# A change to a kernel

A Trainium2 kernel in raw Bass. Each change is traced through the code before it is run; then its result is given, and at the end why.

## The inputs

From the reference program:

~~~python
D_MODEL = 1024
BATCH = 1
SEQ = 1024
DEPTH = 2
GRID_W = 64
CTX_LEN = 256
N_MIXERS = 4
N_A = (DEPTH + 3) // N_MIXERS
N_B = (DEPTH + 2) // N_MIXERS
N_C = (DEPTH + 1) // N_MIXERS
N_D = DEPTH // N_MIXERS
EPS = 1e-6
ROPE_THETA = 10000.0
Q_BLOCK = 128
D_RNN = 1280
RG_BLOCKS = 8
RG_BW = D_RNN // RG_BLOCKS
RG_CONV = 4
RG_CONV_LEFT = 2
RG_C = 8.0
NA_HEADS = 16
NA_DH = D_MODEL // NA_HEADS
NA_KR = 8
NA_KC = 16
GQA_HEADS = 16
GQA_KV = 4
GQA_GROUP = GQA_HEADS // GQA_KV
GQA_DH = D_MODEL // GQA_HEADS
DIFF_HEADS = 8
DIFF_DH = D_MODEL // (2 * DIFF_HEADS)
D_FF = 2816
FFN_CONV = 3
kernel_name = 'hybrid_interleaved_diffusion_trunk'
_drawn_inputs = setup_inputs
def setup_inputs(seed: int = 0) -> dict:
    key = jax.random.key(seed)
    ks = iter(jax.random.split(key, 40))
    f32 = jnp.float32
    D = D_MODEL
    def nrm(shape, scale):
        return jax.random.normal(next(ks), shape, f32) * scale
    def gain(shape):
        return 1.0 + nrm(shape, 0.05)
    u = jax.random.uniform(next(ks), (N_A, 2, D_RNN), f32, 0.9, 0.999)
    return {
        'x': nrm((BATCH, SEQ, D), 1.0),
        'c': nrm((BATCH, D), 1.0),
        'ctx': nrm((BATCH, CTX_LEN, D), 1.0),
        'c_ctx': nrm((D,), 1.0),
        'mod_w': nrm((DEPTH, D, 6 * D), 0.5 * D ** -0.5),
        'mod_b': nrm((DEPTH, 6 * D), 0.02),
        'norm1_g': gain((DEPTH, D)),
        'norm2_g': gain((DEPTH, D)),
        'rg_w_in': nrm((N_A, D, 2 * D_RNN), D ** -0.5),
        'rg_conv_w': nrm((N_A, RG_CONV, D_RNN), RG_CONV ** -0.5),
        'rg_conv_b': nrm((N_A, D_RNN), 0.02),
        'rg_wa': nrm((N_A, 2, RG_BLOCKS, RG_BW, RG_BW), RG_BW ** -0.5),
        'rg_ba': nrm((N_A, 2, D_RNN), 0.02),
        'rg_wx': nrm((N_A, 2, RG_BLOCKS, RG_BW, RG_BW), RG_BW ** -0.5),
        'rg_bx': nrm((N_A, 2, D_RNN), 0.02),
        'rg_lam': jnp.log(u) - jnp.log1p(-u),
        'rg_w_out': nrm((N_A, D_RNN, D), D_RNN ** -0.5),
        'na_w_in': nrm((N_B, D, 3 * D), D ** -0.5),
        'na_rpb': nrm((N_B, NA_HEADS, 2 * NA_KR - 1, 2 * NA_KC - 1), 0.1),
        'na_w_out': nrm((N_B, D, D), D ** -0.5),
        'gqa_w_in': nrm((N_C, D, (GQA_HEADS + 2 * GQA_KV) * GQA_DH), D ** -0.5),
        'gqa_q_norm': gain((N_C, GQA_DH)),
        'gqa_k_norm': gain((N_C, GQA_DH)),
        'gqa_w_out': nrm((N_C, GQA_HEADS * GQA_DH, D), (GQA_HEADS * GQA_DH) ** -0.5),
        'diff_w_in': nrm((N_D, D, 3 * D), D ** -0.5),
        'diff_lq1': nrm((N_D, DIFF_DH), 0.1),
        'diff_lk1': nrm((N_D, DIFF_DH), 0.1),
        'diff_lq2': nrm((N_D, DIFF_DH), 0.1),
        'diff_lk2': nrm((N_D, DIFF_DH), 0.1),
        'diff_subln_g': gain((N_D, 2 * DIFF_DH)),
        'diff_w_out': nrm((N_D, D, D), D ** -0.5),
        'ffn_w_up': nrm((DEPTH, D, 2 * D_FF), D ** -0.5),
        'ffn_conv_w': nrm((DEPTH, FFN_CONV, 2 * D_FF), FFN_CONV ** -0.5),
        'ffn_conv_b': nrm((DEPTH, 2 * D_FF), 0.02),
        'ffn_w_down': nrm((DEPTH, D_FF, D), D_FF ** -0.5),
        'final_g': gain((D,)),
    }
def setup_inputs(seed=0):
    import zlib
    import numpy as np
    out = dict(_drawn_inputs(seed))
    spreads = {}
    factors = {'norm2_g': 2.751,
     'rg_conv_b': 2.989,
     'rg_ba': 31.759,
     'rg_bx': 8.0,
     'na_rpb': 41.196,
     'ffn_conv_b': 7.325}
    for name, (base, spread) in spreads.items():
        noise = np.random.default_rng([zlib.crc32(name.encode()), seed]).standard_normal(out[name].shape)
        drawn = base * np.exp(spread * noise) if base else spread * noise
        out[name] = jnp.asarray(drawn.astype(out[name].dtype))
    for name, factor in factors.items():
        out[name] = (out[name] * factor).astype(out[name].dtype)
    return out
~~~

## The kernel

This version passes the check below. Parts that the changes do not touch are left out, as marked.

~~~python
from contextlib import ExitStack
import concourse.bass as bass
from concourse import mybir
F32 = mybir.dt.float32
F32R = mybir.dt.float32r
ALU = mybir.AluOpType
ACT = mybir.ActivationFunctionType
AX_X = mybir.AxisListType.X
ds = bass.ds
P = 128
D = 1024
SEQ = 1024
CTX = 256
TOK = SEQ + CTX
KD = D // P
D_RNN = 1280
KR = D_RNN // P
# ... lines 18 to 27 left out
QC = 16
NCB = GW // QC
# ... lines 30 to 35 left out
BANK = 512
SLOT = 3 * BANK
# ... lines 38 to 43 left out
def chunks(ntok):
    return [(c, min(BANK, ntok - c)) for c in range(0, ntok, BANK)]
# ... lines 46 to 57 left out
def prime(eng, *sems):
    for s, n in sems:
        eng.nop().then_inc(s, n)
# ... lines 61 to 65 left out
    def __init__(self, eng, sem, base=0):
        self.eng, self.sem, self.base, self.n = eng, sem, base, 0
# ... lines 68 to 73 left out
        self.nc, self.at = nc, at
# ... lines 75 to 83 left out
def build(nc, t, out):
# ... lines 85 to 89 left out
    def sem(name):
        phase_sems.append(nc.alloc_semaphore(name))
        return phase_sems[-1]
# ... lines 93 to 97 left out
    m.sem = sem
    m.xT = nc.dram_tensor("scratch_xT", [KD, P, TOK], F32).ap()
    m.yT = nc.dram_tensor("scratch_yT", [KR, P, TOK], F32).ap()
# ... lines 101 to 123 left out
    m.oT = [Plan(nc, ring_at + (2 + FIRST_PLACE[0]) % 3 * D * 4).put("oT0", [P, SEQ])]
    span = 3 * D * 4
    far = span - KR * P * 4
    m.oraw = [Plan(nc, ring_at + far * i).put(f"oraw{i}", [P, KR, P]) for i in range(2)]
    m.oH = [Plan(nc, ring_at + span + far * i).put(f"oH{i}", [P, KR, P], F32R) for i in range(2)]
    m.oL = [Plan(nc, ring_at + 2 * span + far * i).put(f"oL{i}", [P, KR, P], F32R) for i in range(2)]
    z_at = pl.at
    m.zH = pl.put("zH", [P, KD, TOK], F32R)
    m.zLraw = Plan(nc, pl.at).put("zLraw", [P, KD, TOK])
    m.zL = pl.put("zL", [P, KD, TOK], F32R)
# ... lines 134 to 168 left out
    m.S = w.put("S", [P, 2, 2, NCH * P])
# ... lines 170 to 198 left out
    w.at = max(w.at, arena + (KD + 2) * TOK * 4 + 4 * 13 * P * 4)
# ... lines 200 to 202 left out
    m.ps = es.enter_context(nc.psum_tensor("ps", [P, 8 * BANK], F32))
# ... lines 204 to 258 left out
    at = VEC_AT[name] + i
# ... lines 260 to 267 left out
        at = base + RG_BW * b + P
        sp.dma_start(dst[:, :, RB * b:RB * b + RB], w_in[:, :, at:at + RB]).then_inc(landed, 16)
def setup(nc, m):
    t, sem, ps = m.t, m.sem, m.ps
    NT = TOK // P
    x_in = [sem(f"su_x_in{i}") for i in range(NT)]
# ... lines 274 to 281 left out
    w_in_raw, w_high = sem("su_w_in_raw"), sem("su_w_high")
# ... lines 283 to 318 left out
    with nc.Block() as block:
# ... lines 320 to 394 left out
        def _(act):
# ... lines 396 to 398 left out
            nc.scalar.activation(m.vec[:, 0:P], ps[:, MISC:MISC + P], ACT.Copy).then_inc(vec_ready, 1)
# ... lines 400 to 402 left out
            for i in range(NT):
                act.wait_ge(x_in[i], 16)
                nc.scalar.activation(m.zLraw[:, :, :].rearrange("p k n -> p (k n)")[:, i * D:(i + 1) * D], m.xraw[:, i, :], ACT.Square, accum_out=m.root[:, i:i + 1]).then_inc(summed, 1)
            act.wait_ge(summed, NT)
# ... lines 407 to 416 left out
            for i, (c, n) in enumerate(chunks(TOK)):
                act.wait_ge(spread, i + 1)
                nc.scalar.activation(m.rstd1[:, c:c + n], ps[:, RSTD_BANK + c:RSTD_BANK + c + n], ACT.Copy).then_inc(rstd_ready, 1)
            act.wait_ge(w_in_raw, 16 * HALF)
            act.wait_ge(mod_used, KD - 3)
            for n in range(2):
                nc.scalar.activation(m.wH[:, n, :], m.wraw[:, n, :], ACT.Copy).then_inc(w_high, 1)
            act.wait_ge(vec_T, 2)
            nc.scalar.activation(m.vec[:, P:N_VEC], ps[:, VEC_BANK:VEC_BANK + N_VEC - P], ACT.Copy).then_inc(vec_ready, 1)
        @block.vector
        def _(dve):
# ... lines 428 to 437 left out
            nc.vector.tensor_tensor(m.diag[:, :, :], m.ident[:, :].unsqueeze(1).to_broadcast([P, NT, P]),
                                    m.root[:, :].unsqueeze(2).to_broadcast([P, NT, P]), ALU.mult).then_inc(diagonal, 1)
# ... lines 440 to 442 left out
            dve.wait_ge(res_ready, NT)
# ... lines 444 to 447 left out
            dve.wait_ge(w_high, 2)
# ... lines 449 to 477 left out
class Pieces:
    BANKS = (7, 6, 5)
    def __init__(self, nc, m, tag, l, which, ntok, ztmp):
        self.nc, self.m, self.l, self.which, self.ntok, self.ztmp = nc, m, l, which, ntok, ztmp
# ... lines 482 to 485 left out
        self.scaled, self.high, self.low = [m.sem(f"{tag}_{n}") for n in ("scaled", "high", "low")]
# ... lines 487 to 498 left out
        at, n = self.pieces[c]
# ... lines 500 to 507 left out
        at, n = self.pieces[c]
# ... lines 509 to 514 left out
        at, n = self.pieces[c]
# ... lines 516 to 534 left out
        at, n = self.pieces[c]
        return c, k, at, n, 0 if at < SEQ else 1
    def z_high(self, act, q):
        m = self.m
        c, k, at, n, s = self.place(q)
        act.wait_ge(self.scaled, q + 1)
        self.nc.scalar.activation(m.zH[:, k, at:at + n], self.ztmp[:, q % 2, 0:n], ACT.Identity,
                                  bias=m.mod[:, self.l, s, self.shift + k:self.shift + k + 1]).then_inc(self.high, 1)
    def z(self, dve, q):
# ... lines 544 to 551 left out
        if q > 0:
            c, k, at, n, s = self.place(q - 1)
            dve.wait_ge(self.high, q)
            nc.vector.scalar_tensor_tensor(out=m.zL[:, k, at:at + n], in0=self.ztmp[:, (q - 1) % 2, 0:n],
                                           scalar=m.mod[:, self.l, s, self.shift + k:self.shift + k + 1],
                                           in1=m.zH[:, k, at:at + n].bitcast(F32), op0=ALU.add, op1=ALU.subtract).then_inc(self.low, 1)
# ... lines 558 to 578 left out
def rglru(nc, m, nxt):
    t, sem, ps = m.t, m.sem, m.ps
# ... lines 581 to 585 left out
    w_high, w_ready = sem("rg_w_high"), sem("rg_w_ready")
# ... lines 587 to 590 left out
    dir_order, scans, summed, g_ready, y_ready, y_out = [sem("rg_" + n) for n in ("dir_order", "scans", "summed", "g_ready", "y_ready", "y_out")]
    mod_in, mod_used, mod_row, mod_T, mod_copied = [sem("rg_" + n) for n in ("mod_in", "mod_used", "mod_row", "mod_T", "mod_copied")]
    z_used, bias_made = sem("rg_z_used"), sem("rg_bias_made")
    y_product, y_high, last_y = [sem("rg_" + n) for n in ("y_product", "y_high", "last_y")]
# ... lines 595 to 678 left out
    def gpsimd(gp):
# ... lines 680 to 693 left out
        def whole(h, b):
# ... lines 695 to 697 left out
            elif tile(h, b) > 0:
                gp.wait_ge(y_ready, tile(h, b))
            nc.gpsimd.tensor_tensor(decay(b), xhigh(b).bitcast(F32), xlow(b).bitcast(F32), ALU.add).then_inc(whole_x, 1)
        def store(h, b):
            n = tile(h, b)
            gp.wait_ge(y_ready, n + 1)
            gp.dma_start(m.yT[n], m.GG[:, :]).then_inc(y_out, 16)
# ... lines 705 to 734 left out
    def tensor(pe):
# ... lines 736 to 756 left out
        for u, unit in enumerate(units):
# ... lines 758 to 764 left out
            if kind in "xg":
# ... lines 766 to 770 left out
                else:
                    product(nc, ps, s, TOK, lambda k: wH[:, k * P:(k + 1) * P], lambda k: wL[:, k * P:(k + 1) * P],
                            lambda k: m.zH[:, k, :], lambda k: m.zL[:, k, :], KD).then_inc(unit_done, 1)
# ... lines 774 to 798 left out
        at, n = PIECES[c]
# ... lines 800 to 802 left out
        k, at, n, s = place(q)
# ... lines 804 to 815 left out
    def z_high_part(act, q):
        k, at, n, s = place(q)
        z, gain, shift = z_terms(q)
        if q >= READY:
            act.wait_ge(z_mid_dve, q - READY // 2 + 1)
            nc.scalar.activation(m.zH[:, k, at:at + n], z, ACT.Identity, bias=shift).then_inc(z_high, 1)
# ... lines 822 to 826 left out
        nc.scalar.activation(m.zH[:, k, at:at + n], z, ACT.Copy).then_inc(z_high, 1)
    def z_low_part(dve, q):
        k, at, n, s = place(q)
        z, gain, shift = z_terms(q)
        dve.wait_ge(z_high, q + 1)
        if q < READY:
            nc.vector.tensor_tensor(m.zL[:, k, at:at + n], z, m.zH[:, k, at:at + n].bitcast(F32), ALU.subtract).then_inc(z_low, 1)
        else:
            nc.vector.scalar_tensor_tensor(out=m.zL[:, k, at:at + n], in0=z, scalar=shift, in1=m.zH[:, k, at:at + n].bitcast(F32),
                                           op0=ALU.add, op1=ALU.subtract).then_inc(z_low, 1)
    def scalar(act):
        def split(n):
# ... lines 839 to 844 left out
            if kind in "xg":
                nc.scalar.activation(m.wH[:, n % 3, :], m.wraw[:, n % 3, :], ACT.Copy).then_inc(w_high, 1)
            else:
                rows = P if kind == "main" else 3 * RB
                nc.scalar.activation(m.wH[0:rows, n % 3, 0:4 * RG_BW], m.wraw[0:rows, n % 3, 0:4 * RG_BW], ACT.Copy).then_inc(w_high, 1)
# ... lines 850 to 861 left out
        def high(h, j):
            act.wait_ge(x_conv, xn(h, j) + 1)
            nc.scalar.activation(xhigh(j), xbuf(j), ACT.Copy).then_inc(x_high, 1)
# ... lines 865 to 887 left out
        def rest(h, b):
            act.wait_ge(unit_done, U[("o", h, b)] + 1)
            if b == 0 and h > 0:
                act.wait_ge(y_ready, HALF * h)
# ... lines 892 to 927 left out
        def last_high(j):
            act.wait_ge(y_product, 1 if j < REM else 2)
            act.wait_ge(scans, chain_at(1, NB - 1, 1) + 1 if j < REM else chain_at(1, REM, 0) + 1)
            nc.scalar.activation(m.yH8[:, :] if j < REM else m.yH9[:, :], gate_out(1, j), ACT.Copy).then_inc(y_high, 1)
# ... lines 932 to 994 left out
    def vector(dve):
        to = Order(dve, taps_order)
        do = Order(dve, dir_order)
        def split(n):
# ... lines 999 to 1001 left out
            dve.wait_ge(w_high, n + 1 - MADE)
            kind = blocks[n][0]
            if kind in "xg":
                nc.vector.tensor_tensor(m.wL[:, s, :], m.wraw[:, s, :], m.wH[:, s, :].bitcast(F32), ALU.subtract).then_inc(w_ready, 1)
            elif kind == "main":
                nc.vector.tensor_tensor(m.wL[:, s, 0:4 * RG_BW], m.wraw[:, s, 0:4 * RG_BW], m.wH[:, s, 0:4 * RG_BW].bitcast(F32), ALU.subtract).then_inc(w_ready, 1)
            else:
                part = slice(2 * RB, 3 * RB)
                nc.vector.tensor_tensor(m.wH[part, s, 0:4 * RG_BW], m.wraw[part, s, 0:4 * RG_BW], m.wH[part, s, 0:4 * RG_BW].bitcast(F32),
                                        ALU.subtract).then_inc(w_ready, 1)
# ... lines 1012 to 1020 left out
        def low(h, j):
            dve.wait_ge(x_high, xn(h, j) + 1)
            nc.vector.tensor_tensor(xlow(j), xbuf(j), xhigh(j).bitcast(F32), ALU.subtract).then_inc(x_ready, 1)
# ... lines 1024 to 1050 left out
        def output(h, b):
# ... lines 1052 to 1054 left out
            nc.vector.tensor_tensor(y, sum_of(b), y, ALU.mult).then_inc(y_product if (h, b) in ((1, NB - 1), (1, REM)) else y_ready, 1)
            split(B[("g", h, b)] + 3)
        def last_low(j):
            dve.wait_ge(y_high, 1 if j < REM else 2)
            nc.vector.tensor_tensor(m.yL8[:, :] if j < REM else m.yL9[:, :], gate_out(1, j),
                                    (m.yH8 if j < REM else m.yH9)[:, :].bitcast(F32), ALU.subtract).then_inc(last_y, 1)
# ... lines 1061 to 1154 left out
    part.z_used, part.psum_free, part.unit_done, part.y_out, part.w_ready = z_used, psum_free, unit_done, y_out, w_ready
# ... lines 1156 to 1163 left out
def rg_out(nc, m, norm, nxt):
    sem, ps = m.sem, m.ps
    K = KR
    w = m.t["rg_w_out"][0]
    y_in = [sem(f"p0_y_in{k}") for k in range(KD)]
    y_high, y_low = sem("p0_y_high"), sem("p0_y_low")
    w_raw = [sem(f"p0_w_raw{i}") for i in range(3)]
    w_high, w_ready, unit_done = sem("p0_w_high"), sem("p0_w_ready"), sem("p0_unit_done")
# ... lines 1172 to 1175 left out
    part.w_ready, part.unit_done, part.piece_done = w_ready, unit_done, piece_done
# ... lines 1177 to 1181 left out
    def oraw(mt):
        return (m.oraw[0], m.o1raw, m.oraw[1])[PLACE[mt]][:, :, :]
    def oH(mt):
        return (m.oH[0], m.o1H, m.oH[1])[PLACE[mt]][:, :, :]
    def oL(mt):
# ... lines 1187 to 1191 left out
    def load_w(sp, mt):
        cols = slice(mt * P, (mt + 1) * P)
        dst = oraw(mt)
        landed = w_raw[PLACE[mt]]
        for h in range(2):
            wh = w[h * HALF * P:(h + 1) * HALF * P, cols].rearrange("(b c) n -> c b n", c=RG_BW)
            sp.dma_start(dst[:, h * HALF:h * HALF + HALF - 1, :], wh[0:P]).then_inc(landed, 16)
            for b in range(HALF - 1):
                sp.dma_start(dst[RB * b:RB * b + RB, h * HALF + HALF - 1, :], wh[P:RG_BW, b, :]).then_inc(landed, 16)
    def yH(k):
        return m.zH[:, k, :] if k < KD else (m.yH8, m.yH9)[k - KD][:, :]
    def yL(k):
        return m.zL[:, k, :] if k < KD else (m.yL8, m.yL9)[k - KD][:, :]
# ... lines 1205 to 1207 left out
        at, n = norm.pieces[c]
        return m.sq[:, LAST % 2, at:at + n]
    def sync(sp):
# ... lines 1211 to 1218 left out
        for k in range(KD):
# ... lines 1220 to 1223 left out
            sp.dma_start(m.zLraw[:, k, :], m.yT[k]).then_inc(y_in[k], 16)
# ... lines 1225 to 1233 left out
        for mt in range(5, KD):
            sp.wait_ge(w_ready, mt - 1)
            load_w(sp, mt)
    def w_high_of(act, mt):
        rg = part.prev
        act.wait_ge(w_raw[PLACE[mt]], 16 * W_DMAS * (PLACE[:mt].count(PLACE[mt]) + 1))
# ... lines 1240 to 1248 left out
        nc.scalar.activation(oH(mt), oraw(mt), ACT.Copy).then_inc(w_high, 1)
    def w_low_of(dve, mt):
        dve.wait_ge(w_high, (2, 1)[mt] if mt < 2 else mt + 1)
        nc.vector.tensor_tensor(oL(mt), oraw(mt), oH(mt).bitcast(F32), ALU.subtract).then_inc(w_ready, 1)
    def high(act, k):
        act.wait_ge(y_in[k], 16)
        nc.scalar.activation(yH(k), m.zLraw[:, k, :], ACT.Copy).then_inc(y_high, 1)
    def low(dve, k):
        dve.wait_ge(y_high, k + 1)
        nc.vector.tensor_tensor(yL(k), m.zLraw[:, k, :], yH(k).bitcast(F32), ALU.subtract).then_inc(y_low, 1)
# ... lines 1259 to 1274 left out
        for mt in range(5, KD):
# ... lines 1276 to 1293 left out
        for mt in range(KD - 1):
            norm.add(gp, mt + 1, 0, TOK, sq_of(mt), mt + 1)
        gp.wait_ge(part.prev.bias_made, 16 * GW)
    def tensor(pe):
# ... lines 1298 to 1328 left out
        for mt in range(TOGETHER, LAST):
            pe.wait_ge(w_ready, mt + 1)
            pe.wait_ge(added, FREED[mt] + 1)
            for c, n in chunks(TOK):
                for k in range(K):
# ... lines 1334 to 1337 left out
        for c, (at, n) in enumerate(norm.pieces):
            for k in range(K):
# ... lines 1340 to 1347 left out
    def vector(dve):
# ... lines 1349 to 1357 left out
        def last_add(c):
# ... lines 1359 to 1362 left out
            nc.vector.scalar_tensor_tensor(out=r, in0=ps[:, s * SLOT + at:s * SLOT + at + n], scalar=m.gate[:, 0 if at < SEQ else 1, LAST:LAST + 1], in1=r,
# ... lines 1364 to 1369 left out
        for mt in range(3, KD - 2):
# ... lines 1371 to 1385 left out
        last_add(2)
    part.w_high, part.w_low, part.high, part.low = w_high_of, w_low_of, high, low
    part.sync, part.scalar, part.gpsimd, part.tensor, part.vector = sync, scalar, gpsimd, tensor, vector
    return part
# ... lines 1390 to 1396 stand in the diff
    psum_free = [sem(tag + "psum_free0"), sem(tag + "psum_free1")]
    res_in = [sem(tag + f"res_in{k}") for k in range(KD)]
    piece_done, piece_added = sem(tag + "piece_done"), sem(tag + "piece_added")
    wv = w.rearrange("(k p) n -> p k n", p=P)
# ... lines 1401 to 1406 stand in the diff
    def yH(k):
# ... lines 1408 to 1426 stand in the diff
            sp.wait_ge(w_ready, mt - 1)
# ... lines 1428 to 1434 stand in the diff
        def square(mt):
            act.wait_ge(psum_free[mt % 2], mt // 2 + 1)
            if mt >= 2:
                act.wait_ge(norm.added, mt)
            norm.square(act, mt, 0, ntok, sq_of(mt))
        def last_square(c):
            act.wait_ge(piece_added, c + 1)
# ... lines 1442 to 1453 stand in the diff
        square(KD - 2)
        nxt.early_scalar(act)
        last_square(0)
        norm.root(act, 0)
# ... lines 1458 to 1461 left out
        if norm.n == 3:
            norm.root(act, 1)
            norm.z_high(act, 3)
            norm.z_high(act, 4)
# ... lines 1466 to 1471 stand in the diff
    def tensor(pe):
        def products(s, k, c, n, at, first, last):
            for i, (wt, r) in enumerate(((m.oH[s], yH(k)), (m.oH[s], yL(k)), (m.oL[s], yH(k)))):
                ins = nc.tensor.matmul(ps[:, s * SLOT + c:s * SLOT + c + n], wt[:, k, :], r[:, at:at + n],
                                       start=(first and i == 0), stop=(last and i == 2))
            return ins
        for mt in range(LAST):
            s = mt % 2
# ... lines 1480 to 1492 stand in the diff
        pe.wait_ge(psum_free[s], LAST // 2)
        for c, (at, n) in enumerate(norm.pieces):
            for k in range(K):
                if c == 1 and k == 4:
# ... lines 1497 to 1499 left out
                ins = products(s, k, c * BANK, n, at, k == 0, k == K - 1)
# ... lines 1501 to 1503 left out
    def vector(dve):
        def w_low(mt):
            s = mt % 2
            dve.wait_ge(w_high, mt + 1)
            nc.vector.tensor_tensor(m.oL[s][:, 0:K, :], m.oraw[s][:, 0:K, :], m.oH[s][:, 0:K, :].bitcast(F32), ALU.subtract).then_inc(w_ready, 1)
        def gate(g, mt):
            return m.mod[:, l, g, 2 * KD + mt:2 * KD + mt + 1]
        def add(mt):
# ... lines 1512 to 1514 left out
            for g, (a, b) in enumerate(segs(ntok)):
                r = m.res[:, mt, a:b]
                ins = nc.vector.scalar_tensor_tensor(out=r, in0=ps[:, s * SLOT + a:s * SLOT + b], scalar=gate(g, mt), in1=r, op0=ALU.mult, op1=ALU.add)
            ins.then_inc(psum_free[s], 1)
        def last_add(c):
            at, n = norm.pieces[c]
            s = LAST % 2
            dve.wait_ge(piece_done, c + 1)
            dve.wait_ge(res_in[LAST], 16)
# ... lines 1524 to 1535 stand in the diff
        add(KD - 2)
        nxt.early_vector(dve)
        last_add(0)
        norm.inverse(dve, 0)
# ... lines 1540 to 1551 left out
def ffn(nc, m, l, ntok, norm, tail, nxt):
    t, sem, ps = m.t, m.sem, m.ps
# ... lines 1554 to 1557 left out
    w_high, w_ready = sem(tag + "w_high"), sem(tag + "w_ready")
# ... lines 1559 to 1563 left out
    part.w_ready, part.unit_done, part.item_done, part.item_added = w_ready, unit_done, item_done, item_added
# ... lines 1565 to 1569 left out
    ns = len(segs(ntok))
# ... lines 1571 to 1578 left out
    banks = chunks(ntok)
    bank_free = sem(tag + "bank_free")
    LAST = (NG - 1, "v", 1)
    edge = [c + n for c, n in banks if c + n < SEQ]
    LATE = 5 if tail.n == 3 else 4
# ... lines 1584 to 1595 left out
        before = 2 if s == 0 else 1
# ... lines 1597 to 1631 left out
    def tensor(pe):
# ... lines 1633 to 1663 left out
        def group(part_, i, b0, u0, first):
            k = u = 0
            if with_mod and i in TURN_GROUPS:
                pe.wait_ge(mod_row, TURN_GROUPS.index(i) + 1)
# ... lines 1668 to 1673 left out
            for kind, j in part_[k:]:
                if kind != "d":
# ... lines 1676 to 1687 left out
                    product(nc, ps, s, ntok, lambda n: wH[:, n * P:(n + 1) * P], lambda n: wL[:, n * P:(n + 1) * P],
                            lambda n: m.zH[:, n, :], lambda n: m.zL[:, n, :], KD).then_inc(unit_done, 1)
# ... lines 1690 to 1749 left out
    def early_scalar(act):
        act.wait_ge(raw_in[0], 16)
        act.wait_ge(part.prev.unit_done, KD - 1)
        nc.scalar.activation(m.wH[:, place(0), :], m.wraw[:, place(0), :], ACT.Copy).then_inc(w_high, 1)
    def scalar(act):
        def split(first, i, u0, k, n=1):
            for k in range(k, k + n):
# ... lines 1757 to 1762 left out
                nc.scalar.activation(m.wH[:, place(s), :], m.wraw[:, place(s), :], ACT.Copy).then_inc(w_high, 1)
# ... lines 1764 to 1772 left out
        def group(part_, i, b0, u0, first):
# ... lines 1774 to 1776 left out
            for kind, j in part_:
                if kind != "d":
# ... lines 1779 to 1786 left out
                    nc.scalar.activation(dst[:, 0:ntok], src, ACT.Identity, scale=fcol(m, l, 1, col), bias=fcol(m, l, 3, col)).then_inc(mid, 1)
                    after(first, i, u0, k + 3)
                    if kind == "g":
                        act.wait_ge(g_conv, 2 * i + j + 1)
                        nc.scalar.activation(m.G[:, 0:ntok], m.G[:, 0:ntok], ACT.Silu).then_inc(silu_done, 1)
                    else:
                        act.wait_ge(h_full, 2 * i + j + 1)
                        nc.scalar.activation(m.hH[:, j, 0:ntok], m.V[:, 0:ntok], ACT.Copy).then_inc(h_high, 1)
# ... lines 1795 to 1801 left out
        def last_unit(src, done, col):
            def high(n, at, end):
                act.wait_ge(h_full, KF + n)
                nc.scalar.activation(m.hH[:, 1, at:end], m.V[:, at:end], ACT.Copy).then_inc(h_high, 1)
# ... lines 1806 to 1829 left out
        for mt in range(KD):
            square(0, mt)
        nxt.early_scalar(act)
        for mt in range(3):
            square(1, mt)
        tail.root(act, 0)
        for mt in range(3, KD):
# ... lines 1837 to 1848 left out
    def early_vector(dve):
        dve.wait_ge(w_high, 1)
        nc.vector.tensor_tensor(m.wL[:, place(0), :], m.wraw[:, place(0), :], m.wH[:, place(0), :].bitcast(F32), ALU.subtract).then_inc(w_ready, 1)
    def vector(dve):
        def split(first, i, b0, k, n=1):
            for k in range(k, k + n):
                s = slot(first, k)
                dve.wait_ge(w_high, b0 + k + 1)
                nc.vector.tensor_tensor(m.wL[:, place(s), :], m.wraw[:, place(s), :], m.wH[:, place(s), :].bitcast(F32), ALU.subtract).then_inc(w_ready, 1)
# ... lines 1858 to 1874 left out
        def group(part_, i, b0, u0, first):
# ... lines 1876 to 1879 left out
            for kind, j in part_:
                s = u % 2
                if kind != "d":
# ... lines 1883 to 1895 left out
                    if kind == "v":
                        dve.wait_ge(silu_done, 2 * i + j + 1)
                        nc.vector.tensor_tensor(dst, dst, m.G[:, 0:ntok], ALU.mult).then_inc(h_full, 1)
                    if not (part_ is BODY and (kind, j) == ("g", 0)):
                        after(first, i, b0, k + 3)
                    if with_mod and i in ROW_GROUPS and (kind, j) == ("g", 1):
                        dve.wait_ge(mod_used, KD * (ROW_GROUPS.index(i) + 1))
                        nc.vector.tensor_copy(m.modrow[:, :], ps[:, MACC:MACC + BANK]).then_inc(mod_row, 1)
                    if kind == "v":
                        dve.wait_ge(h_high, 2 * i + j + 1)
                        nc.vector.tensor_tensor(m.hL[:, j, 0:ntok], dst, m.hH[:, j, 0:ntok].bitcast(F32), ALU.subtract).then_inc(h_ready, 1)
# ... lines 1907 to 1956 left out
        def taps_by_bank(order, dst, col):
            for c, n in banks:
                for shift, w in ((-1, fcol(m, l, 0, col)), (1, fcol(m, l, 2, col))):
                    seg = 0 if c < SEQ else SEQ
                    end = min(SEQ, ntok) if c < SEQ else ntok
# ... lines 1962 to 1972 left out
        def add(c, mt):
# ... lines 1974 to 1977 left out
            g = 0 if at < SEQ else 1
# ... lines 1979 to 1990 left out
        for mt in range(KD):
            add(0, mt)
        for mt in range(4):
# ... lines 1994 to 2021 left out
    at = VEC_AT["ffn_conv_b"] + l * 2 * KF if row == 3 else VEC_AT["ffn_conv_w"] + (l * 3 + row) * 2 * KF
    return m.vec[:, ds(col + at, 1)]
def attention(nc, m, norm):
    t, sem, ps = m.t, m.sem, m.ps
# ... lines 2026 to 2028 left out
    w_high, w_ready = sem("na_w_high"), sem("na_w_ready")
    spilled, constants = sem("na_spilled"), sem("na_constants")
    kq_done, kq_high, kq_low = [sem("na_" + n) for n in ("kq_done", "kq_high", "kq_low")]
    v_block, v_done, v_act, v_dve, v_out = [sem("na_" + n) for n in ("v_block", "v_done", "v_act", "v_dve", "v_out")]
    v_in, ctx_in, bias_in = [sem(f"na_v_in{i}") for i in range(3)], [sem(f"na_ctx_in{i}") for i in range(2)], [sem(f"na_bias_in{i}") for i in range(2)]
# ... lines 2034 to 2039 stand in the diff
    w_in = t["na_w_in"][0].rearrange("(k p) n -> p k n", p=P)
    part = Bag()
    SCALE = DH ** -0.5
# ... lines 2043 to 2050 left out
    O_AT = 6 * BANK + 2 * P
    FILL_BANK = 7
    PIECES = [("k", 0, BANK), ("k", BANK, BANK), ("k", SEQ, CTX), ("q", 0, BANK), ("q", BANK, BANK)]
    FIRST_PIECES = [("k", 0, BANK, 0), ("q", 0, BANK, 3), ("k", BANK, BANK, 1), ("q", BANK, BANK, 4), ("k", SEQ, CTX, 2)]
# ... lines 2055 to 2060 stand in the diff
              [(1, 6, 5), (1, 7, 6), (1, 8, 7), (1, 9, 4)]]
    ITEMS = [item for items in ROUNDS for item in items]
    ROUND_AT = [0, 8, 16]
    ROUND_BLOCKS = [range(2, 6), range(6, 14), range(14, 18)]
    V_LAST = [blocks[-1] for blocks in ROUND_BLOCKS]
    N_FIRST = 18
    BLOCKS = N_FIRST + 2 * (NP - 1)
    LAST_BLOCK = 3 * KF
    LAST_UNIT = 2 * KF + KD * (KF // 2 - 1) + len(chunks(TOK)) - 1
    def where(g):
        i, it = divmod(g, NR)
        return i, it // 2, it % 2
# ... lines 2073 to 2077 left out
    def block_done(eng, n):
        if n < 2:
            eng.wait_ge(kq_done, PER)
        elif n in V_LAST:
            eng.wait_ge(v_done, (8, 16, 20)[V_LAST.index(n)])
        elif n < N_FIRST:
            eng.wait_ge(v_block, n - 1 - sum(q < n for q in V_LAST))
        else:
            j = (n - N_FIRST) // 2 + 1
            eng.wait_ge(kq_done, PER * j + (3 if (n - N_FIRST) % 2 == 0 else 5))
# ... lines 2088 to 2092 left out
    def sync(sp):
        def raw(n):
# ... lines 2095 to 2105 left out
            elif n in ROUND_BLOCKS[1]:
# ... lines 2107 to 2112 left out
        def bias(s):
            if s >= NP * NCB:
                return
            i, cb = divmod(s, NCB)
            if s >= 2:
                sp.wait_ge(s_biased, 4 * (s - 1))
            for h in range(2):
                for q in range(QR):
# ... lines 2121 to 2123 left out
                    src = m.biasT[2 * i:2 * i + 2, QC * cb:QC * cb + QC, dr:dr + NA_KR, :].rearrange("h q r c -> q h (r c)")
                    sp.dma_start(m.bias[QC * q:QC * q + QC, s % 2, h, :, at:at + NA_KR * KC], src).then_inc(bias_in[s % 2], 16)
        def values(s):
            if s >= NP * NCB:
                return
            i, cb = divmod(s, NCB)
            if s >= 3:
                sp.wait_ge(o_done, 2 * (s - 2))
            lat = m.vD[0:SEQ, P * i:P * i + P].rearrange("(u a c) f -> a c u f", a=4, c=GW)
            for a in range(4):
                sp.dma_start(m.v[KC * a:KC * a + KC, s % 3, :, :], lat[a, KC_AT[cb]:KC_AT[cb] + KC]).then_inc(v_in[s % 3], 16)
        def context(i):
            if i >= NP:
# ... lines 2137 to 2139 left out
            sp.dma_start(m.vctx[:, i % 2, :, :], m.vD[SEQ:TOK, P * i:P * i + P].rearrange("(u p) f -> p u f", p=P)).then_inc(ctx_in[i % 2], 16)
        def store_v(e):
            hf, tt, b = ITEMS[e]
            evacuated(sp, e)
            sp.dma_start(m.vD[P * tt:P * tt + P, hf * BANK:(hf + 1) * BANK], m.vstage[:, e % 8, :]).then_inc(v_out, 16)
# ... lines 2145 to 2150 stand in the diff
        for k in range(KD):
            sp.dma_start(m.xT[k][:, 0:SEQ], m.res[:, k, 0:SEQ]).then_inc(spilled, 16)
        for n in range(2, 5):
            raw(n)
# ... lines 2155 to 2177 left out
        for s in range(NP * NCB):
            i, cb = divmod(s, NCB)
            bias(s + 2)
            if cb == 0 and i > 0:
                store_o(i - 1)
            if s + 2 == NP // 2 * NCB:
                sp.wait_ge(v_out, 16 * 20)
# ... lines 2185 to 2196 stand in the diff
        gp.wait_ge(w_high, n + 1)
        b = place(n % 3)
        nc.gpsimd.tensor_tensor(m.wL[:, b, :], m.wraw[:, place(n % 2), :], m.wH[:, b, :].bitcast(F32), ALU.subtract).then_inc(w_ready, 1)
    def early_gpsimd(gp):
        pass
    def early_vector(dve):
        dve.wait_ge(w_high, 1)
        nc.vector.tensor_tensor(m.wL[:, place(0), :], m.wraw[:, place(0), :], m.wH[:, place(0), :].bitcast(F32), ALU.subtract).then_inc(w_ready, 1)
    def gpsimd(gp):
# ... lines 2206 to 2209 left out
        w_low(gp, 1)
        w_low(gp, 2)
# ... lines 2212 to 2214 left out
            nc.gpsimd.memset(m.bias[:, :, h, :, 0:LOCAL[h]], MASKED).then_inc(constants, 1)
            nc.gpsimd.memset(m.bias[:, :, h, :, LOCAL[h]:WIDTH[h]], 0.0).then_inc(constants, 1)
        for n in range(3, 20):
            w_low(gp, n)
# ... lines 2219 to 2225 stand in the diff
    def tensor(pe):
        def scores(g):
            i, cb, h = where(g)
            if g == 0:
# ... lines 2230 to 2233 left out
            pe.wait_ge(kq_low, PER * (i + 1))
            n, row = LOCAL[h], KEY_ROW[h]
            for j, (q, k) in enumerate(((m.qH, m.kH), (m.qH, m.kL), (m.qL, m.kH))):
                q, k = q[i % 2], k[i % 2]
                for where_ in ("local", "context"):
                    for hd in range(2):
                        p0, at = DH * hd, S_BANK[hd] * BANK
                        qs = q[p0:p0 + DH, (NCB * h + cb) * P:(NCB * h + cb + 1) * P]
                        if where_ == "local":
                            out = ps[:, at + BANK - n:at + BANK].rearrange("p (r c) -> p r c", c=KC)
                            ks = grid(k[p0:p0 + DH, 0:SEQ])[:, row:row + KEY_ROWS[h], KC_AT[cb]:KC_AT[cb] + KC]
                        else:
                            out = ps[:, at + BANK:at + BANK + CTX]
                            ks = k[p0:p0 + DH, SEQ:TOK]
# ... lines 2248 to 2271 left out
        def values(g):
            i, cb, h = where(g)
# ... lines 2274 to 2276 left out
            if h == 0:
                pe.wait_ge(v_in[s % 3], 64 * (s // 3 + 1))
                if cb == 0:
# ... lines 2280 to 2288 left out
        def fill(j, lo, hi):
            for x in range(lo, hi):
# ... lines 2291 to 2293 left out
                if k == 0:
# ... lines 2295 to 2298 left out
                    else:
                        pe.wait_ge(kq_low, PER * j + p)
# ... lines 2301 to 2304 left out
                if k == KD - 1:
                    ins.then_inc(kq_done, 1)
        def first_pair():
            for c, (at, n) in enumerate(norm.pieces):
                for u in range(2 if c < 2 else 1):
# ... lines 2310 to 2323 left out
                    ins.then_inc(kq_done, 1)
        def v_round(x, blocks):
            items, at = ROUNDS[x], ROUND_AT[x]
            per = 1 if x == 1 else 2
            for n in blocks:
                pe.wait_ge(w_ready, n + 1)
                for q in range(per):
                    k = per * (n - ROUND_BLOCKS[x][0]) + q
                    for e, (hf, tt, b) in enumerate(items):
                        if k == 0:
                            if x == 0 and b < 5:
                                pe.wait_ge(kq_low, [bank for _, _, _, bank in FIRST_PIECES].index(b) + 1)
# ... lines 2336 to 2339 left out
                        zH, zL = m.zH[:, k, tt * P:(tt + 1) * P], m.zL[:, k, tt * P:(tt + 1) * P]
# ... lines 2341 to 2353 left out
        for g in range(NT):
            i, it = divmod(g, NR)
# ... lines 2356 to 2368 left out
        values(NT - 1)
    def split(act, n):
# ... lines 2371 to 2375 left out
        elif n < 3:
# ... lines 2377 to 2379 left out
        nc.scalar.activation(m.wH[:, place(n % 3), :], m.wraw[:, place(n % 2), :], ACT.Copy).then_inc(w_high, 1)
    def early_scalar(act):
        split(act, 0)
    def piece(j, p):
        kind, at, n, b = FIRST_PIECES[p] if j == 0 else (*PIECES[p], FILL_BANK)
        high, low = ((m.kH, m.kL) if kind == "k" else (m.qH, m.qL))
        high, low, src = high[j % 2][:, at:at + n], low[j % 2][:, at:at + n], ps[:, b * BANK:b * BANK + n]
        if kind == "q":
            high, low = [x.rearrange("p (b r c) -> p r b c", b=NCB, c=QC) for x in (high, low)]
            src = src.rearrange("p (r b c) -> p r b c", b=NCB, c=QC)
        return kind, high, low, src
    def scalar(act):
# ... lines 2392 to 2396 left out
        def turned(g):
            act.wait_ge(t_done, 3 * g + 1)
            nc.scalar.activation(m.pT[:, 0, 0:MAIN, :].rearrange("p c q -> p (c q)"), ps[:, T_BANK[0] * BANK:(T_BANK[0] + 1) * BANK], ACT.Copy).then_inc(pT_act, 1)
            act.wait_ge(t_done, 3 * g + 3)
            nc.scalar.activation(m.pT[:, :, MAIN, :], ps[:, REST_AT:REST_AT + 2 * P].rearrange("p (h q) -> p h q", h=2), ACT.Copy).then_inc(pT_act, 1)
        def high(j, p):
            kind, dst, _, src = piece(j, p)
            act.wait_ge(kq_done, PER * j + p + 1)
            if (j, p) == (1, 0):
                act.wait_ge(v_out, 16 * len(ITEMS))
            nc.scalar.activation(dst, src, ACT.Copy, scale=SCALE if kind == "k" else 1.0).then_inc(kq_high, 1)
        def v_copy(x):
            for e in range(ROUND_AT[x], ROUND_AT[x] + len(ROUNDS[x]), 2):
# ... lines 2410 to 2413 left out
                nc.scalar.activation(m.vstage[:, e % 8, :], ps[:, b * BANK:(b + 1) * BANK], ACT.Copy).then_inc(v_act, 1)
# ... lines 2415 to 2424 left out
        for p in range(PER):
            high(0, p)
# ... lines 2427 to 2439 left out
        for g in range(NT):
            i, it = divmod(g, NR)
            if g + 1 < NT:
                exp(g + 1, 0)
# ... lines 2444 to 2451 stand in the diff
    def vector(dve):
        def bias_and_max(g, hd):
            i, cb, h = where(g)
            s = g // 2
# ... lines 2456 to 2471 left out
        def out(g):
            i, cb, h = where(g)
            dve.wait_ge(o_done, g + 1)
            if g % NR == 0 and i >= 2:
                dve.wait_ge(o_out, 16 * (i - 1))
            nc.vector.tensor_copy(grid(m.oT[i % 2][:, :])[:, QR * h:QR * h + QR, QC * cb:QC * cb + QC],
                                  ps[:, O_AT:O_AT + P].rearrange("p (r c) -> p r c", c=QC)).then_inc(o_ready, 1)
        def low(j, p):
            kind, high, dst, src = piece(j, p)
            dve.wait_ge(kq_high, PER * j + p + 1)
            if kind == "k":
                nc.vector.scalar_tensor_tensor(out=dst, in0=src, scalar=SCALE, in1=high.bitcast(F32), op0=ALU.mult, op1=ALU.subtract).then_inc(kq_low, 1)
            else:
                nc.vector.tensor_tensor(dst, src, high.bitcast(F32), ALU.subtract).then_inc(kq_low, 1)
# ... lines 2486 to 2498 left out
        for p in range(PER):
# ... lines 2500 to 2506 left out
        for g in range(NT):
            i, it = divmod(g, NR)
            if g + 1 < NT:
                bias_and_max(g + 1, 0)
                bias_and_max(g + 1, 1)
            if it in FINISHED_AT and i + 1 < NP:
                low(i + 1, FINISHED_AT[it])
            if g >= 1:
                out(g - 1)
# ... lines 2516 to 2521 stand in the diff
    return part
def final(nc, m, norm):
    ps = m.ps
    normed, turned, low_half, high_half, stored = [m.sem("fin_" + n) for n in ("normed", "turned", "low_half", "high_half", "stored")]
    part = Bag()
    NT = SEQ // P
    PER = BANK // P
# ... lines 2529 to 2534 left out
        at, n = norm.pieces[c]
# ... lines 2536 to 2540 left out
    def sync(sp):
        for i in range(NT):
# ... lines 2543 to 2545 left out
        sp.wait_ge(stored, 16 * NT)
# ... lines 2547 to 2550 left out
    def tensor(pe):
        def turn(i):
            pe.wait_ge(normed, KD * (i // PER + 1))
# ... lines 2554 to 2564 left out
        for i in range(1, NT):
            turn(i)
    def scalar(act):
        norm.root(act, 1)
        for i in range(NT):
            act.wait_ge(turned, i + 1)
            nc.scalar.activation(m.outT[:, i, 0:BANK], ps[:, half(i):half(i) + BANK], ACT.Copy).then_inc(low_half, 1)
    def vector(dve):
# ... lines 2573 to 2578 left out
        for i in range(PER):
# ... lines 2580 to 2582 left out
        for i in range(PER, NT):
# ... lines 2584 to 2587 left out
_INS = ['x', 'c', 'ctx', 'c_ctx', 'mod_w', 'mod_b', 'norm1_g', 'norm2_g',
        'rg_w_in', 'rg_conv_w', 'rg_conv_b', 'rg_wa', 'rg_ba', 'rg_wx', 'rg_bx', 'rg_lam', 'rg_w_out',
        'na_w_in', 'na_rpb', 'na_w_out', 'ffn_w_up', 'ffn_conv_w', 'ffn_conv_b', 'ffn_w_down', 'final_g']
# ... lines 2591 to 2607 left out
~~~

## The check

Each version is built for the chip and then run in the instruction-level simulator with its race detector on. The run must end, and the outputs must be finite and agree with the reference within bounds. A version can fail by a data race, a semaphore race, a deadlock, NaN or inf, wrong values, a read of memory that it has not written, or a refusal by the build. The simulator fills memory that was never written with NaN and refuses most reads of bytes that still belong to an earlier tile. The race detector takes semaphore waits and drains, with what follows from them, as order. Queue order serves between TensorE's matmuls and transposes, except in the row-tile case below; on another engine it does not order a compute instruction's write after an earlier compute instruction's read, whatever the distance. It also counts as data races, when nothing orders them, two engines on one PSUM bank and 32-partition quadrant, reads included; two matmuls from different row tiles of one tiling mode into one bank and quadrant; and two Pool instructions in which different Q7 cores both read or both write the same 16 partitions, the cores being counted from each operand's start partition. A wait on an engine's compute instruction covers its earlier compute instructions. Most reads of SBUF or PSUM bytes last written under another tensor's name are refused, padding included.

## Change 1, to the kernel above

~~~diff
--- before.py
+++ after.py
@@ -1390,7 +1390,6 @@
 def project(nc, m, l, w, K, ntok, norm, nxt):
     sem, ps = m.sem, m.ps
     tag = f"p{l}_"
-    y_in = [sem(tag + f"y_in{k}") for k in range(K)]
     y_high, y_ready = sem(tag + "y_high"), sem(tag + "y_ready")
     w_raw = [sem(tag + "w_raw0"), sem(tag + "w_raw1")]
     w_high, w_ready, unit_done = sem(tag + "w_high"), sem(tag + "w_ready"), sem(tag + "unit_done")
@@ -1401,6 +1400,7 @@
     part = Bag()
     part.w_ready, part.unit_done, part.piece_done = w_ready, unit_done, piece_done
     LAST = KD - 1
+    LATE = [(K - 1, 0)] + [(k, BANK) for k in range(K)]
     def load_w(sp, mt):
         cols = slice(mt * P, (mt + 1) * P)
         sp.dma_start(m.oraw[mt % 2][:, 0:K, :], wv[:, :, cols]).then_inc(w_raw[mt % 2], 16)
@@ -1408,19 +1408,15 @@
         return m.zH[:, k, :]
     def yL(k):
         return m.zL[:, k, :]
-    def yraw(k):
-        return m.zLraw[:, k, 0:ntok]
+    def yraw(k, at):
+        return m.oT[1][:, at:at + BANK] if k == K - 1 else m.zLraw[:, k, at:at + BANK]
     def sq_of(mt):
         return m.sq[:, mt % 2, 0:ntok]
     def last_sq(c):
         at, n = norm.pieces[c]
         return m.sq[:, LAST % 2, at:at + n]
     def sync(sp):
-        load_w(sp, 0)
-        for k in range(K):
-            sp.dma_start(yraw(k), m.yT[k][:, 0:ntok]).then_inc(y_in[k], 16)
-            if k == 2:
-                load_w(sp, 1)
+        load_w(sp, 1)
         for k in range(KD):
             sp.dma_start(m.res[:, k, 0:ntok], m.xT[k][:, 0:ntok]).then_inc(res_in[k], 16)
         for mt in range(2, KD):
@@ -1428,7 +1424,7 @@
             load_w(sp, mt)
     def scalar(act):
         def high(mt):
-            act.wait_ge(w_raw[mt % 2], 16 * (mt // 2 + 1))
+            act.wait_ge(w_raw[mt % 2], 16 * ((mt + 1) // 2))
             if mt >= 2:
                 act.wait_ge(unit_done, mt - 1)
             nc.scalar.activation(m.oH[mt % 2][:, 0:K, :], m.oraw[mt % 2][:, 0:K, :], ACT.Copy).then_inc(w_high, 1)
@@ -1442,12 +1438,10 @@
             if c == 0:
                 act.wait_ge(norm.added, LAST)
             norm.square(act, LAST, *norm.pieces[c], last_sq(c))
-        high(0)
-        for k in range(K):
-            if k == 4:
-                high(1)
-            act.wait_ge(y_in[k], 16)
-            nc.scalar.activation(yH(k)[:, 0:ntok], yraw(k), ACT.Copy).then_inc(y_high, 1)
+        prime(act, (w_high, 1))
+        for k, at in LATE:
+            nc.scalar.activation(yH(k)[:, at:at + BANK], yraw(k, at), ACT.Copy).then_inc(y_high, 1)
+        high(1)
         for mt in range(2, KD):
             high(mt)
             square(mt - 2)
@@ -1466,6 +1460,7 @@
             norm.z_high(act, 5)
             last_square(2)
     def gpsimd(gp):
+        gp.wait_ge(y_ready, len(LATE))
         norm.clear(gp)
         for mt in range(KD - 1):
             norm.add(gp, mt + 1, 0, ntok, sq_of(mt), mt + 1)
@@ -1480,13 +1475,11 @@
             pe.wait_ge(w_ready, mt + 1)
             if mt >= 2:
                 pe.wait_ge(psum_free[s], mt // 2)
-            for k in range(K):
-                if mt == 0:
-                    pe.wait_ge(y_ready, k + 1)
-                for i, (wt, r) in enumerate(((m.oH[s], yH(k)), (m.oH[s], yL(k)), (m.oL[s], yH(k)))):
-                    for c, n in chunks(ntok):
-                        ins = nc.tensor.matmul(ps[:, s * SLOT + c:s * SLOT + c + n], wt[:, k, :], r[:, c:c + n],
-                                               start=(k == 0 and i == 0), stop=(k == K - 1 and i == 2))
+            for c, n in chunks(ntok):
+                for k in range(K):
+                    if mt == 0 and (k, c) in LATE:
+                        pe.wait_ge(y_ready, LATE.index((k, c)) + 1)
+                    ins = products(s, k, c, n, c, k == 0, k == K - 1)
             ins.then_inc(unit_done, 1)
         s = LAST % 2
         pe.wait_ge(w_ready, LAST + 1)
@@ -1524,12 +1517,11 @@
             r = m.res[:, LAST, at:at + n]
             nc.vector.scalar_tensor_tensor(out=r, in0=ps[:, s * SLOT + at:s * SLOT + at + n], scalar=gate(0 if at < SEQ else 1, LAST), in1=r,
                                            op0=ALU.mult, op1=ALU.add).then_inc(piece_added, 1)
-        w_low(0)
-        for k in range(K):
-            if k == 4:
-                w_low(1)
-            dve.wait_ge(y_high, k + 1)
-            nc.vector.tensor_tensor(yL(k)[:, 0:ntok], yraw(k), yH(k)[:, 0:ntok].bitcast(F32), ALU.subtract).then_inc(y_ready, 1)
+        prime(dve, (w_ready, 1))
+        for x, (k, at) in enumerate(LATE):
+            dve.wait_ge(y_high, x + 1)
+            nc.vector.tensor_tensor(yL(k)[:, at:at + BANK], yraw(k, at), yH(k)[:, at:at + BANK].bitcast(F32), ALU.subtract).then_inc(y_ready, 1)
+        w_low(1)
         for mt in range(KD - 2):
             add(mt)
             w_low(mt + 2)
@@ -2034,6 +2026,8 @@
     s_done, s_biased, exp_done, recip = [sem("na_" + n) for n in ("s_done", "s_biased", "exp_done", "recip")]
     scaled = [sem("na_scaled0"), sem("na_scaled1")]
     t_done, pT_act, pT_dve, o_done, o_ready, o_out = [sem("na_" + n) for n in ("t_done", "pT_act", "pT_dve", "o_done", "o_ready", "o_out")]
+    y_in, y_high = [sem(f"na_y_in{k}") for k in range(KD - 1)], sem("na_y_high")
+    out_raw, out_high = sem("na_out_raw"), sem("na_out_high")
     NP = KD
     NR = 2 * NCB
     NT = NP * NR
@@ -2055,6 +2049,7 @@
     PER = len(PIECES)
     CUTS = [(2, 4), (8, 9), (11, 14), (16, 20), (24, 26), (28, 30), (32, 35), (40, 40)]
     FINISHED_AT = {0: 0, 2: 1, 3: 2, 5: 3, 6: 4}
+    SPLIT_AT = [(), (0,), (1,), (2,), (3,), (4,), (5, 6), ()]
     V_BANKS = (5, 6, 7, 0, 3, 1, 4, 2)
     ROUNDS = [[(0, tt, b) for tt, b in enumerate(V_BANKS)],
               [(0, 8, 5), (0, 9, 6)] + [(1, tt, b) for tt, b in enumerate(V_BANKS[2:])],
@@ -2145,6 +2140,8 @@
         def store_o(i):
             sp.wait_ge(o_ready, NR * (i + 1))
             sp.dma_start(m.yT[i][:, 0:SEQ], m.oT[i % 2][:, :]).then_inc(o_out, 16)
+        def reload(k):
+            sp.dma_start(m.zLraw[:, k, 0:SEQ], m.yT[k][:, 0:SEQ]).then_inc(y_in[k], 16)
         raw(0)
         raw(1)
         sp.wait_ge(part.prev.item_added, 2 * KD)
@@ -2185,12 +2182,19 @@
             values(s + 2)
             if cb == 0:
                 context(i + 1)
+                if i == NP - 1:
+                    sp.wait_ge(kq_done, PER * NP)
+                    for k in range(NP - 2):
+                        reload(k)
+            elif cb == 1 and i == NP - 1:
+                sp.wait_ge(o_out, 16 * (NP - 1))
+                reload(NP - 2)
+                sp.dma_start(m.oraw[0][:, 0:KD, :], t["na_w_out"][0].rearrange("(k p) n -> p k n", p=P)[:, :, 0:P]).then_inc(out_raw, 16)
             elif cb == 2:
                 raw(22 + 2 * i)
             elif cb == 3:
                 raw(23 + 2 * i)
-        store_o(NP - 1)
-        sp.wait_ge(o_out, 16 * NP)
+        sp.wait_ge(o_out, 16 * (NP - 1))
     def w_low(gp, n):
         if n >= BLOCKS:
             return
@@ -2219,7 +2223,11 @@
         for g in range(NT):
             i, it = divmod(g, NR)
             scale(g)
-            if it == 1:
+            if i == NP - 1:
+                for k in SPLIT_AT[it]:
+                    gp.wait_ge(y_high, k + 1)
+                    nc.gpsimd.tensor_tensor(m.zL[:, k, 0:BANK], m.zLraw[:, k, 0:BANK], m.zH[:, k, 0:BANK].bitcast(F32), ALU.subtract)
+            elif it == 1:
                 w_low(gp, 20 + 2 * i)
             elif it == 4:
                 w_low(gp, 21 + 2 * i)
@@ -2444,8 +2452,15 @@
                 exp(g + 1, 1)
             if it in FINISHED_AT and i + 1 < NP:
                 high(i + 1, FINISHED_AT[it])
+            if g == NT - 1:
+                act.wait_ge(out_raw, 16)
+                nc.scalar.activation(m.oH[0][:, 0:KD, :], m.oraw[0][:, 0:KD, :], ACT.Copy).then_inc(out_high, 1)
             turned(g)
-            if it == 1:
+            if i == NP - 1:
+                for k in SPLIT_AT[it]:
+                    act.wait_ge(y_in[k], 16)
+                    nc.scalar.activation(m.zH[:, k, 0:BANK], m.zLraw[:, k, 0:BANK], ACT.Copy).then_inc(y_high, 1)
+            elif it == 1:
                 split(act, 20 + 2 * i)
             elif it == 4:
                 split(act, 21 + 2 * i)
@@ -2516,6 +2531,8 @@
             turned(g)
             if g + 1 < NT:
                 inverse(g + 1)
+        dve.wait_ge(out_high, 1)
+        nc.vector.tensor_tensor(m.oL[0][:, 0:KD, :], m.oraw[0][:, 0:KD, :], m.oH[0][:, 0:KD, :].bitcast(F32), ALU.subtract)
         out(NT - 1)
     part.early_scalar, part.early_gpsimd, part.early_vector = early_scalar, early_gpsimd, early_vector
     part.sync, part.scalar, part.gpsimd, part.tensor, part.vector = sync, scalar, gpsimd, tensor, vector
~~~

### Trace

1. The diff, hunk by hunk.
- `project`: its `y_in` list goes. `LATE = [(K-1,0)] + [(k,BANK) ...]` gives nine half-row pieces. `yraw(k, at)` reads `m.oT[1]` for k=7, else `zLraw`.
- `project.sync`: the loads of weight block 0 and of `yT` go. `load_w(sp, 1)` comes first.
- `project.scalar`: the `w_raw` target becomes `16*((mt+1)//2)`. `prime(act,(w_high,1))` replaces `high(0)`, and nine copies replace eight.
- `project.gpsimd`: waits for `y_ready` 9 before `norm.clear`.
- `project.tensor`: bank loop outside, k inside, with waits only for pieces in LATE.
- `project.vector`: primes `w_ready`, makes nine low halves, then `w_low(1)`.
- `attention`: new `na_y_in0..6`, `na_y_high`, `na_out_raw`, `na_out_high` and `SPLIT_AT`.
- `attention.sync`: `reload(0..5)` at s=28, `reload(6)` and a load of `oraw[0]` at s=29. The last `store_o(7)` goes, and the closing wait becomes 16*7.
- Pool, ACT and DVE in attention: split rows 0..6 of bank 0, and split the first output weight block into `oH[0]`, `oL[0]`.

2. Weight counts in `project`. mt=1: `w_raw[1]` ≥ 16, first load. mt=2: `w_raw[0]` ≥ 16, and block 2 is now the first load on that semaphore. mt=3: 32 on `w_raw[1]`. mt=7: 64, the fourth load there. `prime` supplies count 1 of `w_high` and `w_ready`, so `w_low(1)` waits for 2 and PE mt=0 waits for 1. The sums agree.

3. PE, first block. Bank 0, k=0..6: no wait; k=7: `LATE.index((7,0))+1` = 1. Bank 512, k=0: wait 2; k=7: wait 9. Each bank opens with `k == 0` and closes with `k == K - 1`, so each accumulation group owns its bank. Pieces in LATE plus rows 0..6 of bank 0 cover all 16 halves.

4. Do rows 0..6 of `zL`, `oL[0]` and `oT[1]` reach `project` in order? The Pool split and the DVE `oL[0]` subtraction carry no increment, and ACT reads `oT[1]` without a wait. That rests on what separates attention from `project`; the lines that join phases are left out. The printed design (semaphores collected per phase, old `load_w(sp,0)` issued with no wait) fits a barrier there, but no printed line proves it, so no finding is taken from this.

5. Names and aliases. `zLraw` and `zL` are the same bytes. `reload(k)` writes 1024 columns as `zLraw`; Pool overwrites columns 0:512 as `zL`; `project` reads columns 512:1024 as `zLraw`, last written under that name. For k=7 the source is `oT[1]`, since pair 7 has 7%2 = 1. Each read finds its own name. Pool operands are all SBUF, hence legal.

6. Is `zH`/`zL` still read by PE when reload lands? SP runs `sp.wait_ge(kq_done, PER * NP)`, 40, before `reload(0)`; that is the last fill, and the V rounds come earlier on PE. ACT writes `zH[:, k, 0:BANK]` after `y_in[k]`, so it inherits that order. No overwrite hazard here.

7. `oraw[0]` starts at `ring_at` and uses 8*128*4 = 4096 bytes, a slot that may be `oT0`. Its DMA follows `sp.wait_ge(o_out, 16 * (NP - 1))`, 112, all seven stores, and also the kq wait. `oH[0]` follows `out_raw`, `oL[0]` follows `out_high`. The old occupants are finished.

8. Deadlock? ACT at g=57 waits `y_in[0]`. SP at s=28 needs `s_biased` 4*29 = 116 (bias for g=57, DVE trip 56), `o_ready` 56 (`out(55)`, trip 56), `o_done` 56 and kq 40. All of these precede ACT's wait. At s=29 it needs `s_biased` 120 (DVE trip 58) and `o_done` 58; ACT needs row 6 only at g=62 and `out_raw` at g=63. No cycle shows in the printed lines. The displaced `split`/`w_low` calls had n=34 and 35 against BLOCKS = 18+14 = 32; for `w_low`, `if n >= BLOCKS: return` makes them empty.

9. Does each `reload(k)` read `yT[k]` after `store_o(k)` has landed? `store_o(k)` is issued at the first s of pair k+1: store 4 at s=20, store 5 at s=24, store 6 at s=28. For row 6, the 112 wait orders it. For rows 0..5 at s=28 SP itself has no `o_out` wait; order must come through another engine. The carrier is DVE: `if g % NR == 0 and i >= 2: dve.wait_ge(o_out, 16 * (i - 1))`.
- `out(48)`, i=6: waits 80, stores 0..4.
- `out(56)`, i=7: waits 96, stores 0..5.
SP's `store_o(6)` waits `o_ready` ≥ 56, which covers `out(0)` to `out(55)` only. So SP inherits 80, not 96. Rows 0..4 are ordered; row 5 is not.

10. Can another SP wait carry store 5? `s_biased` 116 is DVE trip 56, before `out(56)` in trip 57. `o_done` 56 is PE `values(55)`. `kq_done` 40 is earlier still. The waits hidden in `context` and `raw` cannot be read. Both the store and the reload sit on SP's queue, but the Trainium skill's DMA page says that two DMAs on one queue are not ordered, and that a dependent DMA must be issued after the first's completion semaphore. The one doubt: DVE waits on `bias_in` for loads issued after store 5, which would help only if a later DMA's completion covered an earlier one; the same page denies it.

11. The removed waits: `o_out` 16*8 loses its eighth store along with it, so 112 is reachable. The old closing wait stood before every `yT` read; the new reads at s=28 come before its replacement.

12. Weighing. Counts, banks, names and liveness hold in the printed lines; the phase boundary cannot be seen. The standing fault is the DRAM read of `yT[5]` by `reload(5)`, with only 80 of the needed 96 inherited. In time the store has almost surely landed, so values would be right; the expected failure is the race detector's report on that pair, unless it credits queue order among SP's DMAs.

Verdict before the run: it fails with a data race (chance of passing: 42 in 100).

### Result

The version passed the check.

## Why change 1 passed

A near version failed with a data race:

~~~text
RaceCondition: Single-core race (core 0)
READ(oT1_109) without proper synchronization with prior op WRITE(acc_95) which is Pool instruction #338, but this READ is only synchronized with Pool instructions through #337.
Prior Instruction I-20005 :  PL Memset out=[dt.float32@acc_95_set:[[1280, 128], [1, 1280]]] mode=Const constant=0  update:S[n11_added]++1
Current Instruction I-24015 : ACT Activation out=[dt.float32r@zH_73_set+8960:[[10240, 128], [1, 512]]] in=[dt.float32@oT1_109_set:[[1024, 128], [1, 512]], 0, 1, 0] func=ActivationFunctionType.Copy  update:S[p1_y_high]++1
~~~

From that version to this one:

~~~diff
--- before.py
+++ after.py
@@ -1425,5 +1425,5 @@
     def scalar(act):
         def high(mt):
-            act.wait_ge(w_raw[mt % 2], 16 * (mt // 2 + 1))
+            act.wait_ge(w_raw[mt % 2], 16 * ((mt + 1) // 2))
             if mt >= 2:
                 act.wait_ge(unit_done, mt - 1)
@@ -1461,4 +1461,5 @@
             last_square(2)
     def gpsimd(gp):
+        gp.wait_ge(y_ready, len(LATE))
         norm.clear(gp)
         for mt in range(KD - 1):
~~~

The easiest place to break is pair 7, which no longer goes through DRAM. `yraw(k, at)` reads it from `m.oT[1]`, and in the near version the Pool is free to start `norm.clear` meanwhile. The near version's message names this pair: the ACT Copy reading `oT1_109` (I-24015), and the Pool Memset of `acc_95` (I-20005). The report that these two conflict means `acc` and `oT1` share bytes; the placing lines are not printed. I-24015 writes `zH` at offset 8960 = 7*1280, 512 columns, so it is LATE's first piece, (7, 0).

The passing version has `gp.wait_ge(y_ready, len(LATE))` before `norm.clear(gp)`. Count 9 is reached only after DVE's ninth subtraction, and DVE waits `y_high` 1 to 9 first, so both ACT's and DVE's reads of `oT[1]` precede the memset. The other line that differs, the `w_raw` target, mends a separate fault that the message does not report: with `16 * (mt // 2 + 1)`, `high(2)` would wait for 32 on `w_raw[0]`, which needs the load of block 4, and that load waits for block 2's `w_ready`, a deadlock. The rule, from the message: a write on another engine needs a wait that carries the earlier reads.

The `yT[5]` read is also ordered, likely by later DMAs. PE waits `v_in` for s=27, issued at SP's s=25, after `store_o(5)` at s=24; SP's `o_done` 56 at s=28 carries that wait. How the checker credits it is not shown.

The trace in hindsight. Step 10 went wrong. It met the right carrier, "loads issued after store 5", and dismissed it with "the same page denies it". The DMA page denies completion order per issuing engine, with a later k = 1 DMA as its example. It also says a semaphore increment lands only after every earlier write from that SDMA engine. Store 5 spans 128 partitions, so k = 16. The bias DMAs have an outermost dim of `QC = 16` on both sides, so k = 16 too, and their full count covers all engines of the store. The stated check adds that a wait on an engine's compute instruction covers its earlier compute instructions, though it does not name DMAs. Step 9's "SP inherits 80, not 96" counted `o_out` alone and left out this route. So its "row 5 is not", step 12's "standing fault" and the verdict fall with it.

Step 1 listed the Pool's new `y_ready` wait, but no later step asked which bytes `norm.clear` writes or why the wait stands there. That was the real hazard. The alias of `acc` and `oT1` is not printed, but the wait itself was a reason to ask.

To carry over. When a phase starts reading a buffer left on chip by the phase before, check that every engine clearing memory that shares bytes with it at the start of the new phase waits for those reads. Before calling a DMA unordered, follow waits on later DMAs of the same queue and compare their engine counts k.
